# A change to a kernel

A Trainium2 kernel in Tile. Each change is traced through the code before it is run; then its result is given, and at the end why.

## The inputs

From the reference program:

~~~python
D_MODEL = 1024
BATCH = 1
SEQ = 1024
DEPTH = 1
DEC_BATCH = 8
DEC_SEQ = 8
PAST_LEN = 1024
PAGE_SIZE = 128
HEAD_DIM = 64
MIX_WIDTH = D_MODEL
RW_WIDTH = MIX_WIDTH // 2
AT_WIDTH = MIX_WIDTH - RW_WIDTH
RW_HEADS = RW_WIDTH // HEAD_DIM
AT_HEADS = AT_WIDTH // HEAD_DIM
DECAY_LORA = 32
AAA_LORA = 32
GATE_LORA = 64
RW_COLS = 3 * RW_WIDTH + DECAY_LORA + AAA_LORA + GATE_LORA
IN_COLS = RW_COLS + 3 * AT_WIDTH
GN_EPS = 64e-5
RMS_EPS = 1e-6
WINDOWS = (128, 512, 2048)
DILATIONS = (1, 4, 16)
MAX_WINDOW = max(WINDOWS)
ATT_BLOCK = 128
N_GROUPS = 4
EXPERTS_PER_GROUP = 8
N_EXPERTS = N_GROUPS * EXPERTS_PER_GROUP
TOP_K = 2
D_EXPERT = 256
PLE_DIM = 256
kernel_name = 'hymba_rwkv7_dilated_alibi_hmoe_step'
~~~

The reference program's inputs, by name, type and shape:

~~~text
x_prompt: float32 [1, 1024, 1024]
x_sample: float32 [8, 8, 1024]
state_wkv: float32 [1, 8, 8, 64, 64]
state_shift: float32 [1, 8, 1664]
cache_k_win: float32 [1, 8, 1024, 8, 64]
cache_v_win: float32 [1, 8, 1024, 8, 64]
p_prompt: float32 [1, 1, 1024, 256]
p_sample: float32 [1, 8, 8, 256]
norm_mix: float32 [1, 1024]
w_in: float32 [1, 1024, 3200]
mu: float32 [1, 1664]
w0: float32 [1, 512]
w2: float32 [1, 32, 512]
a0: float32 [1, 512]
a2: float32 [1, 32, 512]
g2: float32 [1, 64, 512]
k_k: float32 [1, 512]
k_a: float32 [1, 512]
r_k: float32 [1, 8, 64]
ln_x_w: float32 [1, 512]
ln_x_b: float32 [1, 512]
attn_gain: float32 [1, 512]
w_out: float32 [1, 1024, 1024]
norm_ffn: float32 [1, 1024]
w_group: float32 [1, 1024, 4]
b_group: float32 [1, 4]
w_expert_router: float32 [1, 1024, 32]
b_expert_router: float32 [1, 32]
w_gate: float32 [1, 32, 1024, 256]
w_up: float32 [1, 32, 1024, 256]
w_down: float32 [1, 32, 256, 1024]
norm_ple: float32 [1, 1024]
w_ple: float32 [1, 256, 1024]
w_ple_gate: float32 [1, 1024, 1024]
norm_final: float32 [1024]
~~~

## The kernel

This version passes the check below. Parts that the changes do not touch are left out, as marked.

~~~python
import math
import numpy as np
from contextlib import ExitStack
import concourse.bass as bass
import concourse.tile as tile
from concourse import mybir
from concourse.bass import ds
from concourse.masks import make_identity
F32 = mybir.dt.float32
F32R = mybir.dt.float32r
F16 = mybir.dt.float16
I32 = mybir.dt.int32
# ... lines 13 to 15 left out
PSUM = bass.MemoryType.PSUM
# ... lines 17 to 20 left out
T = NP + NS
# ... lines 22 to 25 left out
TT = [(i * 128, min(128, T - i * 128)) for i in range(9)]
XB = 4
NCH = [(0, 384), (384, 384), (768, 320)]
class K:
# ... lines 30 to 32 left out
    def pool(self, name, bufs=1, space=None, side="left"):
        kw = dict(side=side, reuse_waits="tile") if space is None else dict(side=side, space=space)
        return self.tc.tile_pool(name=name, bufs=bufs, **kw)
    def split(self, hi, lo, src, lo_eng=None, hi_eng=None):
        nc = self.nc
        (hi_eng or nc.scalar).activation(hi, src, AF.Copy) if (hi_eng or nc.scalar) is nc.scalar else hi_eng.tensor_copy(hi, src)
# ... lines 39 to 41 left out
        return bass.AP(tensor=vec.tensor, offset=vec.offset, ap=[[0, 128], [1, n]])
    def rstd(self, pool, ss, n, width, eps, scale, tag):
        nc = self.nc
        ms = pool.tile([128, width], F32, tag=tag + "m", name=tag + "m")
        nc.vector.tensor_scalar(ms[:n], ss, scale, eps, op0=ALU.mult, op1=ALU.add)
# ... lines 47 to 49 left out
    def consts(self):
# ... lines 51 to 53 left out
        self.ident = c.tile([128, 128], F32, name="ident")
        make_identity(nc, self.ident)
# ... lines 56 to 76 left out
    def phase1(self):
        nc, tc, I, O = self.nc, self.tc, self.I, self.O
        with ExitStack() as es:
            P = lambda n, b=1, s=None: es.enter_context(self.pool(n, b, s))
# ... lines 81 to 86 left out
            self.ps1 = P("ps1", 3, PSUM)
            self.pt1 = pt = P("pt1", 2, PSUM)
            ex = ExitStack()
            self.xm = ex.enter_context(self.pool("xm", 2))
            self.pm1 = ex.enter_context(self.pool("pm1", 3, PSUM))
# ... lines 92 to 104 left out
            with ExitStack() as e1:
                ep = e1.enter_context(self.pool("ep"))
                for p in range(4):
                    x = []
                    for j in range(3):
# ... lines 110 to 114 left out
                        x.append(t)
# ... lines 116 to 125 left out
            nc.tensor.transpose(p[:117, 0, :], self.sh.rearrange("p a b -> p (a b)"), self.ident)
# ... lines 127 to 130 left out
    def vectors(self, c1):
# ... lines 132 to 142 left out
        nc.tensor.transpose(pv[:, 0, :121], vrow[:121, :], self.ident[:121, :121])
        nc.tensor.transpose(pv[:, 1, :20], vrow2[:20, :], self.ident[:20, :20])
# ... lines 145 to 148 left out
        nc.vector.tensor_scalar(vec2[:, 20:24], vec2[:, 4:8], -1.0, 1.0, op0=ALU.mult, op1=ALU.add)
# ... lines 150 to 153 left out
        nc.scalar.activation(self.bonr, self.bones, AF.Copy)
        self.omu = c1.tile([128, 13], F32, name="omu")
        nc.vector.tensor_scalar(self.omu, vec[:, 0:13], -1.0, 1.0, op0=ALU.mult, op1=ALU.add)
        self.mss = c1.tile([128, NB, 13], F32, name="mss")
        nc.vector.tensor_tensor(self.mss, vec[:, 17:121].rearrange("p (b t) -> p b t", b=NB),
                                vec[:, None, 0:13].to_broadcast([128, NB, 13]), op=ALU.mult)
# ... lines 160 to 162 left out
    def norm1(self, xp, sm, ahead, after):
# ... lines 164 to 170 left out
        def load(i):
            t0, n = TT[i]
# ... lines 173 to 176 left out
        def scale(i):
            n = TT[i][1]
# ... lines 179 to 187 left out
        for i, (t0, n) in enumerate(TT):
            if i + 1 < len(TT):
# ... lines 190 to 192 left out
            if i + XB < len(TT):
                load(i + XB)
            for g in range(2):
                p = self.pt1.tile([128, 4, 128], F32, tag="tr", name="ptr")
                for k in range(4):
                    kk = 4 * g + k
                    nc.tensor.transpose(p[:, k, :n], h[:n, kk * 128:(kk + 1) * 128], self.ident[:n, :n])
                s = slice(4 * g, 4 * g + 4)
# ... lines 201 to 216 left out
    def project(self, ct, out, chunks=range(3)):
# ... lines 218 to 226 left out
        for (n0, nn) in [NCH[c] for c in chunks]:
# ... lines 228 to 233 left out
            if ct < 13:
                nc.scalar.activation(tmp[:, n0 + 1:n0 + nn + 1], p[:, :nn], AF.Copy, scale=vec[:, ct:ct + 1])
                if n0 + nn == T:
                    nc.scalar.activation(tmp[:, NP:T:8], self.mss[:, :, ct], AF.Copy)
                    o = NP - 1 - n0
                    nc.scalar.activation(self.sh[:, :, ct], p[:, o:o + 65:8], AF.Copy)
                nc.vector.scalar_tensor_tensor(out[:, n0:n0 + nn], p[:, :nn], self.omu[:, ct:ct + 1],
                                               tmp[:, n0:n0 + nn], op0=ALU.mult, op1=ALU.add)
            else:
                a = nc.scalar.activation(out[:, n0:n0 + nn], p[:, :nn], AF.Copy, scale=0.125 if ct < 17 else 1.0)
# ... lines 244 to 248 left out
    def qkv_out(self, ct, out, qp, out_i):
# ... lines 250 to 266 left out
        for g in range(3):
            tiles = TT[4 * g:4 * g + 4]
            p = self.pt1.tile([128, 4, 128], F32, tag="tr", name="ptk")
            for q, (t0, n) in enumerate(tiles):
                nc.tensor.transpose(p[:n, q, :], out[:, t0:t0 + n], self.ident)
# ... lines 272 to 276 left out
    def lora(self, lora, lp):
# ... lines 278 to 296 left out
        nc.scalar.activation(sw[64:65, :], tw[32:33, :], AF.Copy)
# ... lines 298 to 303 left out
        for (t0, n) in TT:
# ... lines 305 to 310 left out
        for j in range(4):
            aa = lp.tile([128, T], F32, tag="ag", name="aa", bufs=3)
            gg = lp.tile([128, T], F32, tag="ag", name="gg", bufs=3)
            for (n0, nn) in NCH:
                p = pm.tile([128, 512], F32, tag="m", name="pa")
# ... lines 316 to 318 left out
                p = pm.tile([128, 512], F32, tag="m", name="pg")
# ... lines 320 to 324 left out
    def rwkv_ops(self, p, xr, xk, xv, ep):
# ... lines 326 to 353 left out
        for (n0, nn) in NCH:
            pn = pm.tile([128, 512], F32, tag="m", name="pn")
            for x in (sh, sl):
                nc.tensor.matmul(pn[:, :nn], self.bonr, x[:, n0:n0 + nn], start=(x is sh), stop=(x is sl))
# ... lines 358 to 362 left out
        nc.gpsimd.tensor_scalar(k, a, vec[:, 4 + p:5 + p], vec[:, 20 + p:21 + p], op0=ALU.mult, op1=ALU.add)
# ... lines 364 to 368 left out
        for (n0, nn) in NCH:
            pb = pm.tile([128, 512], F32, tag="m", name="pb")
            for x in (sh, sl):
                nc.tensor.matmul(pb[:, :nn], self.bonr, x[:, n0:n0 + nn], start=(x is sh), stop=(x is sl))
            nc.vector.tensor_tensor(bv[:, n0:n0 + nn], pb[:, :nn], xv[:, n0:n0 + nn], op=ALU.mult)
        nc.gpsimd.tensor_scalar(bv, bv, 1.0, vec[:, 16 + p:17 + p], op0=ALU.mult, op1=ALU.add)
# ... lines 375 to 408 left out
class K2(K):
    def consts2(self, es):
        nc, I = self.nc, self.I
        c = es.enter_context(self.pool("const2", side="right"))
        self.v2 = c.tile([128, 32], F32, name="vec2")
        t = c.tile([128, 840], F32, name="cst")
        self.cst = t
        self.tri, self.tri_s = t[:, 0:128], t[:, 128:192]
        self.bones, self.mskp, self.msks, self.bm = t[:, 192:320], t[:, 320:448], t[:, 448:576], t[:, 576:584]
        self.xid = t[:, 584:840].rearrange("p (t c) -> p t c", c=8)
    def dram2(self):
        t = lambda n, s: self.dp.tile(s, F32, name=n)
        self.MX = t("MX", [8, 128, T])
        self.ABd = t("ABd", [8, 2, 2, 8, 32, 32])
        self.ABs = t("ABs", [8, 64, 64])
        self.XZ = t("XZ", [8, 64, 64])
    def pools2c(self, es):
        nc = self.nc
        self.c2 = c2 = es.enter_context(self.pool("c2", side="right"))
        self.zero = []
        def z(nm, shape):
            t = c2.tile([128] + shape, F32, name=nm)
            self.zero.append(t)
            return t
# ... lines 433 to 442 stand in the diff
        nc = self.nc
        for t in self.zero:
            m = nc.gpsimd.memset(t, 0.0)
            self.tc.add_manual_dep(m.ins, self.xg[5].ins.name, mybir.DependencyInfo(mybir.DependencyClass.Sync, mybir.DependencyReason.DATA))
        for t in self.TT:
            for q in (32, 96):
                for b in (0, 64):
                    m = nc.gpsimd.memset(t[q:q + 32, :, :, b:b + 32], 0.0)
# ... lines 451 to 458 stand in the diff
        P = lambda n, b=1, s=None: es.enter_context(self.pool(n + ("s" if smp else ""), b, s, "right"))
        if smp:
            self.kbufs = 1
            self.p2 = {"k": P("ps2", 1, PSUM)}
# ... lines 463 to 470 stand in the diff
    def nxt(self, nm):
        lst = getattr(self, nm)
        self.cnt[nm] += 1
        return lst[(self.cnt[nm] - 1) % len(lst)]
    def ps(self, name, tag="k"):
        return self.p2[tag].tile([128, 512], F32, tag=tag, name=name, bufs=self.kbufs if tag == "k" else 1)
    def phase2a(self):
        G = self.G = {}
        for u in range(EARLY):
            self.first(u)
        self.keys(0, G[0])
        self.nc.sync.dma_start(self.pc, self.PC.rearrange("q c n -> c q n"))
    def first(self, u):
        if u < 8:
            self.G[u] = self.prepA(u)
            self.solve(u, self.G[u])
    def second(self, u):
        if u < 8:
            self.prepB(u, self.G[u])
            self.join(u, self.G[u])
# ... lines 491 to 497 stand in the diff
                first(u)
        for u in range(8):
            y = self.e2.tile([128, 512], F32, tag="y", name="y", bufs=2)
            self.chain(u, G[u], y)
            first(u + 3)
            second(u + 1)
            self.epilogue(128 * u, y, 128)
        ptr = self.ps("pS")
        for p in range(4):
            nc.tensor.transpose(ptr[:, p * 128:(p + 1) * 128], self.S[:, p, :], self.ident)
        so = self.e2.tile([128, 4, 128], F32, tag="o2", name="so", bufs=2)
        nc.vector.tensor_copy(so, ptr.rearrange("p (i k) -> p i k", i=4))
        ov = O['wkv_p'].rearrange("(p h) v k -> h v p k", h=2)
        for hh in range(2):
            q = slice(hh * 64, hh * 64 + 64)
            nc.sync.dma_start(ov[hh], so[q, :, q])
    def phase2s(self):
        y = self.e2.tile([128, 512], F32, tag="y", name="y")
        G = self.prepA('s')
        self.prepB('s', G)
        self.solve_s(G)
        self.sample2(G, y)
        self.epilogue(NP, y, 64)
    def pair_load(self, dst, src, t0, nck):
        for hh in range(2):
            for c in range(nck):
                q, t = slice(hh * 64, hh * 64 + 64), t0 + 64 * c
                self.nc.sync.dma_start(dst[q, c, :, q], src[:, q, t:t + 64].rearrange("p k t -> k p t"))
    def prepA(self, u):
# ... lines 527 to 533 stand in the diff
        c0 = 16 if smp else 2 * u
        nc.sync.dma_start(AR[:, :, 0:nck, :], self.ARd[:, :, c0:c0 + nck, :].rearrange("p k c t -> k p (c t)"))
        bb = self.nxt('bb')
        self.pair_load(bb, self.BB, t0, nck)
        G['Pc'] = self.pc[:, :, 16:24] if smp else self.pc[:, :, 2 * u:2 * u + 2]
        msk = (self.msks if smp else self.mskp)[:, None, :].to_broadcast([128, 4, 128])
        G['msk'] = msk
        for c in range(nck):
            pg = self.ps("pgb").rearrange("p (i t) -> p i t", i=4)
            for p in range(4):
                nc.tensor.matmul(pg[:, p, :], bb[:, c, p, :], AR[:, p, c, :], start=True, stop=True)
            nc.vector.tensor_tensor(LAB[:, c], pg, msk, op=ALU.mult)
        if smp:
            nc.sync.dma_start(self.ABs.rearrange("(p h) j t -> (h j) p t", h=2), LAB[:, 0, :, 0:64])
        else:
            for hh in range(2):
                for b in range(2):
                    q = hh * 64 + b * 32
                    nc.sync.dma_start(self.ABd[u, hh, b].rearrange("s j t -> j s t"),
                                      LAB[q:q + 32].rearrange("p c i t -> p (c i) t")[:, :, 32 * b:32 * b + 32])
        for c in range(nck):
            pg = self.ps("pk").rearrange("p (i t) -> p i t", i=4)
            for p in range(4):
                nc.tensor.transpose(pg[:, p, :], bb[:, c, p, :], self.ident)
            nc.scalar.activation(Bt[:, c], pg, AF.Copy)
# ... lines 559 to 563 left out
    def prepB(self, u, G):
        nc = self.nc
        smp = u == 's'
        nck, t0, n = (1, NP, 64) if smp else (2, 128 * u, 128)
        vt = G['Vt'] = self.nxt('vt')
# ... lines 569 to 571 left out
        xv = self.e2.tile([128, 4, 128], F32, tag="xv", name="xv", bufs=1 if smp else 2)
        nc.sync.dma_start(xv[:, :, 0:n], self.XV[:, :, t0:t0 + n].rearrange("p k t -> k p t"))
        for t in ("LAK", "Kt"):
            G[t] = self.chk.tile([128, nck, 4, 128], F32, tag=t, name=t)
        v4 = lambda x: x.rearrange("p (i t) -> p i t", i=4)
        for c in range(nck):
            pg = v4(self.ps("pgk"))
            for p in range(4):
                nc.tensor.matmul(pg[:, p, :], kb[:, c, p, :], G['AR'][:, p, c, :], start=True, stop=True)
            nc.scalar.activation(G['LAK'][:, c], pg, AF.Copy)
            nc.gpsimd.tensor_tensor(G['LAK'][:, c], G['LAK'][:, c], G['msk'], op=ALU.mult)
        for c in range(nck):
            pg = v4(self.ps("pk"))
            for p in range(4):
                nc.tensor.transpose(pg[:, p, :], kb[:, c, p, :], self.ident)
            nc.scalar.activation(G['Kt'][:, c], pg, AF.Copy)
        pg = v4(self.ps("pvt"))
        for p in range(4):
            nc.tensor.transpose(pg[:n, p, :], xv[:, p, 0:n], self.ident)
        for c in range(nck):
            for hh in range(2):
                q = slice(hh * 64, hh * 64 + 64)
                nc.scalar.activation(vt[q, c, :, q], pg[c * 64:c * 64 + 64, :, q], AF.Copy)
    def solve(self, u, G):
# ... lines 596 to 606 left out
        for t in range(31):
            m, c = 31 - t, t // 4 + 1
            o = tmp[:, :m * c].rearrange("p (j c) -> p j c", c=c)
            nc.vector.tensor_tensor(o, At[:, t, t + 1:32][:, :, None].to_broadcast([128, m, c]),
                                    X[:, t, None, 0:c].to_broadcast([128, m, c]), op=ALU.mult)
            nc.vector.tensor_tensor(X[:, t + 1:32, 0:c], X[:, t + 1:32, 0:c], o, op=ALU.add)
        G['X'] = X
    def join(self, u, G):
        nc, sv, X = self.nc, self.sv, G['X']
        TT = G['TT'] = self.TT[u % 2]
# ... lines 617 to 622 left out
        for q in range(2):
            for hh in range(2):
                for b in range(2):
                    d, r = 64 * q + 32 * b, hh * 64 + b * 32
                    nc.scalar.activation(TT[d:d + 32, :, :, r:r + 32], rv[r:r + 32, :, q], AF.Copy)
        X2 = sv.tile([128, 8, 32], F32, tag="X2", name="X2")
        px = self.ps("px")
        for hh in range(2):
            q0, q1 = hh * 64, hh * 64 + 32
            for s in range(8):
                nc.tensor.matmul(px[q1:q1 + 32, s * 32:s * 32 + 32], G['LAB'][q0:q0 + 32, s // 4, s % 4, 32:64],
# ... lines 634 to 637 left out
        for hh in range(2):
            q1 = hh * 64 + 32
            px = self.ps("px2")[:, 0:128].rearrange("p (c i k) -> p c i k", c=2, i=2)
# ... lines 641 to 644 left out
            for q in range(2):
                nc.vector.tensor_copy(TT[64 * q:64 * q + 32, :, :, q1:q1 + 32], px[64 * q:64 * q + 32])
    def solve_s(self, G):
        nc, sv = self.nc, self.sv
        A8 = sv.tile([64, 8, 8], F32, tag="A8", name="A8")
        X8 = sv.tile([64, 8, 8], F32, tag="X8", name="X8")
        XT8 = sv.tile([64, 8, 8], F32, tag="XT8", name="XT8")
        tmp = sv.tile([64, 64], F32, tag="t8", name="t8")
        diag = lambda d, s: bass.AP(tensor=d.tensor, offset=d[s].offset, ap=[[520, 8], [64, 8], [1, 8]])
        for s in range(8):
            nc.sync.dma_start(A8[8 * s:8 * s + 8], diag(self.ABs, s))
        nc.gpsimd.memset(X8, 0.0)
        nc.gpsimd.memset(X8.rearrange("p a b -> p (a b)")[:, 0:64:9], 1.0)
        for t in range(1, 8):
            o = tmp[:, :t * t].rearrange("p (c j) -> p c j", j=t)
            nc.vector.tensor_tensor(o, A8[:, 0:t, t][:, None, :].to_broadcast([64, t, t]),
                                    X8[:, 0:t, 0:t].rearrange("p j c -> p c j"), op=ALU.mult)
            nc.vector.tensor_reduce(X8[:, t, 0:t], o, axis=AX.X, op=ALU.add)
        nc.vector.tensor_copy(XT8, X8.rearrange("p t c -> p c t"))
        z = sv.tile([128, 8, 64], F32, tag="tms", name="z8", bufs=2)
        nc.gpsimd.memset(z, 0.0)
        nc.sync.dma_start(self.XZ.rearrange("s m k -> m s k"), z[0:64])
        for s in range(8):
            nc.sync.dma_start(diag(self.XZ, s), XT8[8 * s:8 * s + 8])
        TT = G['TT'] = sv.tile([64, 8, 64], F32, tag="TTs", name="TTs")
        nc.sync.dma_start(TT, self.XZ.rearrange("s m k -> m s k"))
    def chain(self, u, G, y):
# ... lines 672 to 709 stand in the diff
        e2, sv = self.e2, self.sv
        sv_ = I['state_wkv'][0].rearrange("(c d) h v k -> d h v c k", d=2)
        ov = O['wkv_s'].rearrange("(c d) h v k -> d h v c k", d=2)
        for p in range(4):
            s0 = sv.tile([128, 4, 128], F32, tag="s0s", name="s0s", bufs=4)
            for d in range(2):
                for hh in range(2):
                    nc.sync.dma_start(s0[d * 64:d * 64 + 64, :, hh * 64:hh * 64 + 64], sv_[d, 2 * p + hh])
            pt = self.ps("pst")
            for b4 in range(4):
                nc.tensor.transpose(pt[:, b4 * 128:(b4 + 1) * 128], s0[:, b4, :], self.ident)
            ST = sv.tile([128, 8, 64], F32, tag="ST", name="ST", bufs=2)
            nc.scalar.activation(ST, pt.rearrange("p (b v) -> p b v", v=64), AF.Copy)
            wy = sv.tile([128, 128], F32, tag="wys", name="wys", bufs=2)
            for hh in range(2):
                q = slice(hh * 64, hh * 64 + 64)
                pb = self.ps("pws").rearrange("p (b v) -> p b v", v=64)
                nc.tensor.matmul(pb, G['AR'][q, p, 0, :], ST[q], start=True, stop=True)
                t = sv.tile([128, 8, 64], F32, tag="tms", name="tms", bufs=2)
                nc.vector.tensor_tensor(t, pb, self.bm[:, :, None].to_broadcast([128, 8, 64]), op=ALU.mult)
                nc.vector.tensor_reduce(wy[:, q], t.rearrange("p b v -> p v b"), axis=AX.X, op=ALU.add)
            pa = self.ps("pas")
            nc.tensor.matmul(pa[:, :128], G['LAK'][:, 0, p, :], G['Vt'][:, 0, p, :], start=True, stop=True)
            nc.vector.tensor_tensor(wy, wy, pa[:, :128], op=ALU.add)
            pu = self.ps("pus")
            nc.tensor.matmul(pu[:, :128], G['TT'][:, 2 * p:2 * p + 2, :].rearrange("m h k -> m (h k)"), wy[0:64, :], start=True, stop=True)
            u = sv.tile([128, 128], F32, tag="us", name="us", bufs=2)
            nc.vector.tensor_tensor(u, pu[:, :128], self.bones, op=ALU.mult)
            py = self.ps("pys")
            nc.tensor.matmul(py[64:128, :128], G['LAB'][:, 0, p, 64:128], u, start=True, stop=True)
            nc.vector.tensor_tensor(y[0:64, p * 128:(p + 1) * 128], py[64:128, :128], wy[64:128, :], op=ALU.add)
            s1 = self.ps("s1s").rearrange("p (b v) -> p b v", v=64)
            for j, (src, lhs) in enumerate(((G['Vt'][:, 0, p, :], G['Kt']), (u, G['Bt']))):
                ux = sv.tile([128, 8, 64], F32, tag="tms", name="ux", bufs=2)
                for hh in range(2):
                    q = slice(hh * 64, hh * 64 + 64)
                    nc.gpsimd.tensor_tensor(ux[q], src[q, None, q].to_broadcast([64, 8, 64]),
                                            self.bm[q, :, None].to_broadcast([64, 8, 64]), op=ALU.mult)
                nc.tensor.matmul(s1, lhs[:, 0, p, :], ux, start=(j == 0), stop=(j == 1))
            nc.vector.tensor_tensor(ST, s1, ST, op=ALU.add)
            nc.gpsimd.tensor_tensor(ST, ST, G['Pc'][:, p, :, None].to_broadcast([128, 8, 64]), op=ALU.mult)
            pt = self.ps("pso")
            for b4 in range(4):
                nc.tensor.transpose(pt[:, b4 * 128:(b4 + 1) * 128], ST[:, 2 * b4:2 * b4 + 2, :].rearrange("p b v -> p (b v)"), self.ident)
            so = sv.tile([128, 4, 128], F32, tag="sos", name="sos")
            nc.scalar.activation(so, pt.rearrange("p (b k) -> p b k", k=128), AF.Copy)
# ... lines 756 to 758 left out
    def epilogue(self, t0, y, n):
        nc, vec, sv, e2 = self.nc, self.v2, self.sv, self.e2
        yv = y[:n].rearrange("p (h v) -> p h v", v=64)
        mu = sv.tile([128, 8], F32, tag="mu", name="mug", bufs=2)
        nc.vector.tensor_reduce(mu[:n], yv, axis=AX.X, op=ALU.add)
        nc.gpsimd.tensor_scalar(mu[:n], mu[:n], 1.0 / 64, None, op0=ALU.mult)
        nc.gpsimd.tensor_tensor(yv, yv, mu[:n, :, None].to_broadcast([n, 8, 64]), op=ALU.subtract)
        o = e2.tile([128, 4, 128], F32, tag="o2", name="o2", bufs=2)
# ... lines 767 to 769 left out
        nc.vector.tensor_reduce(va[:n], sq[:n], axis=AX.X, op=ALU.add)
        r = self.rstd(sv, va[:n], n, 8, 64e-5, 1.0 / 64, "gn")
        nc.gpsimd.tensor_tensor(yv, yv, r[:n, :, None].to_broadcast([n, 8, 64]), op=ALU.mult)
        gb = e2.tile([128, 2, 4, 128], F32, tag="gb", name="gb")
        for j, src in enumerate((self.BV, self.GG)):
            nc.sync.dma_start(gb[:, j, :, :n], src[:, :, t0:t0 + n].rearrange("p k t -> k p t"))
        pt = self.ps("pyt").rearrange("p (i t) -> p i t", i=4)
        for p in range(4):
            nc.tensor.transpose(pt[:, p, :n], y[:n, p * 128:(p + 1) * 128], self.ident[:n, :n])
        o = e2.tile([128, 4, 128], F32, tag="o2", name="o2", bufs=2)
        for p in range(4):
            nc.vector.scalar_tensor_tensor(o[:, p, :n], pt[:, p, :n], vec[:, 12 + p:13 + p], gb[:, 0, p, :n], op0=ALU.mult, op1=ALU.add)
# ... lines 782 to 802 left out
class K3(K2):
    def dram3(self):
        self.ATS = self.dp.tile([NS, 512], F32, name="ATS")
    def attn_out(self, pool, X, at, n, i0, gat, tags=("asq", "an", "ao"), bufs=1, w=512):
# ... lines 807 to 809 left out
        ss = pool.tile([128, 1], F32, tag="ass", name="ass", bufs=2)
        nc.scalar.activation(sq[:n], at[:n], AF.Square, accum_out=ss[:n])
        r = self.rstd(pool, ss[:n], n, 1, 1e-6, 1.0 / 512, "ar")
        an = t(1)
        nc.vector.scalar_tensor_tensor(an[:n], at[:n], r[:n], gat[:n], op0=ALU.mult, op1=ALU.mult)
        p = X()
        for k in range(4):
            nc.tensor.transpose(p[:, k, :n], an[:n, k * 128:(k + 1) * 128], self.ident[:n, :n])
        o = t(2).rearrange("p (k t) -> p k t", t=128)
        nc.scalar.activation(o[:, :, :n], p[:, :, :n], AF.Copy)
        return nc.sync.dma_start(self.MX[4:8, :, i0:i0 + n].rearrange("k p t -> p k t"), o[:, :, :n])
    def hidden(self):
        self.pools2a(self.ecs)
        self.phase2a()
    def phase123(self):
        ec, e2 = ExitStack(), ExitStack()
        es = self.ecs = ExitStack()
        self.consts2(ec)
        self.pools2c(ec)
        self.phase1()
        with ExitStack() as ea:
            with es:
                self.pools2(es)
                self.phase2()
# ... lines 834 to 840 stand in the diff
            self.phase2s()
            def then():
                e2.close()
                ec.close()
                self.ahead()
            self.phase3([(0, 5, 8), (1, 0, 8), (2, 0, 8), (3, 0, 8)], 3, (3, 2, 1, 1), {AHEAD: then})
    def ahead(self):
        pass
    def setup_s(self, es):
        c3 = es.enter_context(self.pool("c3", side="left"))
        self.gat = c3.tile([128, 512], F32, name="gat")
        self.nc.sync.dma_start(self.gat, self.bcast_row(self.I['attn_gain'], 512))
        self.os = c3.tile([128, 8, 128], F32, name="os")
    def setup(self, es):
        c3 = es.enter_context(self.pool("c3b", side="left"))
        self.at = c3.tile([128, 8, 512], F32, name="at")
        self.qk = es.enter_context(self.pool("qk3", 2, side="left"))
        self.heads = {}
    def head(self, h, ia, ib):
        if (h, ia) in self.heads:
            return
        nc, w = self.nc, 128 * ib
        dup = lambda x, r, step, a, b: bass.AP(tensor=x.tensor, offset=x[0, r:r + 1, a:a + 1].offset, ap=[[step, 2], [NP, 64], [1, b - a]])
# ... lines 864 to 884 left out
    def phase3(self, pairs, depth, banks, hooks={}):
        nc, tc, I, O = self.nc, self.tc, self.I, self.O
        gat, at = self.gat, self.at
        with ExitStack() as es:
            P = lambda n, b=1, s=None: es.enter_context(self.pool(f"{n}{len(pairs)}", b, s, "left"))
            w3 = P("w3", 2)
            s3 = P("s3", 6)
            if pairs[-1][0] < 3:
                pa = P("pa3", 1, PSUM)
            else:
                pa = self.pa = self.es.enter_context(self.pool("pa3", 1, PSUM, "left"))
            ps_ = lambda t, n: pa.tile([128, 512], F32, tag="SToX"[n], name=t, bufs=banks[n])
            S = lambda: ps_("pS", 0)
# ... lines 898 to 904 left out
            for p, ia, ib in pairs:
# ... lines 906 to 908 left out
                for hh in range(2):
                    h = 2 * p + hh
                    r = slice(hh * 64, hh * 64 + 64)
# ... lines 912 to 921 left out
                    for i in range(ia, ib):
# ... lines 923 to 926 left out
                        for c0 in range(0, nb * 128, 512):
                            n = min(512, nb * 128 - c0)
                            ps = S()
                            for a in range(2):
                                nc.tensor.matmul(ps[:, :n], q[:, a, i * 128:(i + 1) * 128], k[:, c0:c0 + n], start=(a == 0), stop=(a == 1))
                            m = s3.tile([128, 1], F32, tag=f"m{c0}", name="m")
                            bo = 128 * (7 - i) + c0
                            nc.vector.tensor_tensor_reduce(s[:, c0:c0 + n], ps[:, :n], bias[:, bo:bo + n], 1.0, -3e38,
                                                           ALU.add, ALU.max, m)
                            ms.append(m)
# ... lines 937 to 949 left out
                        for b0 in range(0, nb, 4):
                            m = min(4, nb - b0)
                            px = X()
                            for b in range(m):
                                nc.tensor.transpose(px[:, b, :], s[:, (b0 + b) * 128:(b0 + b + 1) * 128], self.ident)
                            if b0:
                                nc.vector.tensor_copy(pt[:, b0:b0 + m, :], px[:, :m, :])
                            else:
                                nc.scalar.activation(pt[:, b0:b0 + m, :], px[:, :m, :], AF.Copy)
                        for b in range(nb):
                            nc.tensor.matmul(po, pt[:, b, :], v[:, b, :], start=(b == 0), stop=(b == nb - 1))
                        nc.vector.tensor_scalar(at[:, i, h * 64:h * 64 + 64], po[:, r], rd, None, op0=ALU.mult)
                        if hh == 0:
                            continue
                        if p == 3 and i > 0:
                            self.attn_out(w3, X2, at[:, i - 1, :], 128, i * 128 - 128, gat)
            if pairs[-1][0] == 3:
                self.attn_out(w3, X2, at[:, 7, :], 128, 896, gat)
    def phase3s(self):
        nc, tc, I, O = self.nc, self.tc, self.I, self.O
        ck, cv = I['cache_k_win'][0].rearrange("b t h d -> b t (h d)"), I['cache_v_win'][0].rearrange("b t h d -> b t (h d)")
        with ExitStack() as es:
            P = lambda n, b=1, s=None: es.enter_context(self.pool(n, b, s, "left"))
            c3 = P("c3s")
# ... lines 974 to 980 stand in the diff
            qs = c3.tile([128, 4, NS], F32, name="qs")
            ks = c3.tile([128, 4, NS], F32, name="ks")
            nc.sync.dma_start(qs, self.QT.rearrange("k p t -> p k t"))
            nc.sync.dma_start(ks, self.KT.rearrange("k p t -> p k t"))
            qb = c3.tile([128, 8, 4, 32], F32, name="qb")
            nc.gpsimd.memset(qb, 0.0)
            for hh in range(2):
                r = slice(hh * 64, hh * 64 + 64)
                nc.gpsimd.tensor_copy(qb[r, :, :, hh * 8:hh * 8 + 8], qs[r].rearrange("p k (b t) -> p b k t", t=8))
            for b in range(8):
                vs = w3.tile([8, 512], F32, tag="vs", name="vs", bufs=2)
                nc.sync.dma_start(vs, self.VS[8 * b:8 * b + 8, :])
                kt, vc, ms = [], [], []
                s = w3.tile([128, 776], F32, tag="s", name="ss3", bufs=2)
                for j in range(6):
                    for x, nm, src in ((kt, "kc", ck), (vc, "vc", cv)):
                        t = w3.tile([128, 512], F32, tag=nm, name=nm, bufs=7 if nm == "kc" else 9)
                        x.append(t)
                        s0 = src[b, 256 * j:256 * j + 256, :].rearrange("(m r) c -> m r c", r=16)[:, 0:8, :] if j < 2 else \
                            src[b, 128 * j + 256:128 * j + 384, :]
                        nc.sync.dma_start(t, s0)
                    px = X()
                    for p in range(4):
                        nc.tensor.transpose(px[:, p, :], kt[j][:, p * 128:(p + 1) * 128], self.ident)
                    kt[j] = w3.tile([128, 4, 128], F32, tag="kt", name="kts", bufs=4)
                    nc.scalar.activation(kt[j], px, AF.Copy)
                    c0, n = (512, 264) if j > 3 else (0, 512)
                    if j in (0, 4):
                        ps = S()
                    for p in range(4):
                        nc.tensor.matmul(ps[32 * p:32 * p + 32, 128 * j - c0:128 * j - c0 + 128], qb[:, b, p, :], kt[j][:, p, :],
                                         start=True, stop=True)
                    if j == 5:
                        for p in range(4):
                            nc.tensor.matmul(ps[32 * p:32 * p + 32, 256:264], qb[:, b, p, :], ks[:, p, b * 8:b * 8 + 8], start=True, stop=True)
                    if j in (3, 5):
                        m = s3.tile([128, 1], F32, tag=f"m{c0}", name="mS")
                        nc.vector.tensor_tensor_reduce(s[:, c0:c0 + n], ps[:, 0:n], sb[:, c0:c0 + n], 1.0, -3e38, ALU.add, ALU.max, m)
                        ms.append(m)
# ... lines 1020 to 1026 left out
                for j0, m in ((0, 4), (4, 3)):
                    px = X()
                    for j in range(m):
                        n = 8 if j0 + j == 6 else 128
                        nc.tensor.transpose(px[:n, j, :], s[:, (j0 + j) * 128:(j0 + j) * 128 + n], self.ident)
                    m = min(m, 6 - j0)
                    nc.scalar.activation(pt[:, j0:j0 + m, :], px[:, :m, :], AF.Copy)
                nc.vector.tensor_copy(pt[:8, 6, :], px[:8, 2, :])
                po = X()[:, 0, :]
                for j in range(7):
                    for p in range(4):
                        o = slice(32 * p, 32 * p + 32)
# ... lines 1039 to 1058 left out
class K4(K3):
# ... lines 1060 to 1065 left out
    def ahead(self):
        P = lambda n, b=1: self.es.enter_context(self.pool(n, b, None, "right"))
# ... lines 1068 to 1074 left out
        nc.vector.tensor_tensor(wr, wr, gfc[:, :, None].to_broadcast([128, KC, 36]), op=ALU.mult)
# ... lines 1076 to 1087 left out
    def pools4(self, es):
        P = lambda n, b=1, s=None: es.enter_context(self.pool(n, b, s, "right"))
        self.wr.append(P("wrb", 2))
# ... lines 1091 to 1095 left out
        self.ps = P("ps4", 1, PSUM)
        self.ng = 0
        self.moe_fns()
    def pst(self, tag):
        t, bufs = dict(y=("S", 3), t=("T", 2), h=("X", 1), g=("o", 1))[tag]
        pool = self.pa
        if tag == "g":
            self.ng += 1
            if self.ng % 2 == 0:
                pool = self.ps
        return pool.tile([128, 512], F32, tag=t, name="p4" + tag, bufs=bufs)
    def hold(self, d, after):
        if after is not None:
            self.tc.add_manual_dep(d.ins, after.ins.name, mybir.DependencyInfo(mybir.DependencyClass.Sync, mybir.DependencyReason.DATA))
    def load_w(self, j, after=(None, None), part=(0, 1)):
        nc, I = self.nc, self.I
        r = self.W.setdefault(j, [])
        for g in part:
# ... lines 1114 to 1121 left out
            r.append(t)
    def split_w(self, j, q, eng=None, after=None):
# ... lines 1124 to 1126 left out
        self.W[j][0].append(t[0])
        self.W[j][1].append(t[1])
        o = slice(2 * (q % 2), 2 * (q % 2) + 2)
        self.hold(self.split(t[0], t[1], self.W[j][2][q // 2][:, o], lo_eng=eng), after)
    def load_d(self, j, after=None):
# ... lines 1132 to 1145 left out
    def mm3(self, p, a, b, k0, k1, kn, c=slice(0, 512)):
# ... lines 1147 to 1150 left out
    def phase4(self):
        with ExitStack() as es:
            self.phase4_(es.enter_context(self.pool("p4", side="right")))
        self.dr.append(self.es.enter_context(self.pool("drc", 2, side="right")))
        self.moe_start()
    def phase4_(self, p4):
# ... lines 1157 to 1180 left out
        M, X, R = {}, {}, {}
        nt = len(TT)
        o = ORD
        xa = self.wr[0].tile([128, 2, D], F32, tag="r", name="xa")
        def load(i):
            t0, n = TT[i]
# ... lines 1187 to 1190 left out
        def parts(i):
            n = TT[i][1]
# ... lines 1193 to 1197 left out
        def proj(i, j):
            n = TT[i][1]
            c = slice(512 * j, 512 * j + 512)
            p = self.pst("y")
            self.mm3(p[:n], M[i], self.W[j - 2], 0, KC, KC)
            return nc.vector.tensor_tensor(X[i][:n, c], p[:n], X[i][:n, c], op=ALU.add)
        def norm(i):
            t0, n = TT[i]
# ... lines 1206 to 1213 left out
        def logits(i, last=False):
            n = TT[i][1]
            x2 = X[i]
            ht = self.w2.tile([128, KC, 128], F32, tag="t5", name="ht")
            for g in range(2):
                p = self.pst("t").rearrange("p (a b) -> p a b", b=128)
                for k in range(4):
                    nc.tensor.transpose(p[:, k, :n], x2[:n, (4 * g + k) * 128:(4 * g + k + 1) * 128], self.ident[:n, :n])
                if last and g:
                    nc.vector.tensor_copy(ht[:, 4 * g:4 * g + 4, :n], p[:, :, :n])
                else:
                    nc.scalar.activation(ht[:, 4 * g:4 * g + 4, :n], p[:, :, :n], AF.Copy)
            if last:
# ... lines 1227 to 1230 left out
            nc.vector.scalar_tensor_tensor(lgs[:n, POS[i], :], p[:n], R.pop(i)[:n], rb[:n], op0=ALU.mult, op1=ALU.add)
        def route(i0, nb):
            V = lambda t, *w, dt=F32: p4.tile([128] + list(w), dt, tag=t, name="r" + t)
            B = lambda x, *w: x.to_broadcast([128] + list(w))
            tt, lg = nc.vector.tensor_tensor, lgs[:, i0:i0 + nb, :]
            def first_max(src, w, iota, tag):
# ... lines 1237 to 1239 left out
                nc.vector.scalar_tensor_tensor(ix, ix, -64.0, B(iota[:, None, :], nb, w), op0=ALU.mult, op1=ALU.add)
# ... lines 1241 to 1249 left out
            nc.vector.tensor_reduce(se, t48.rearrange("p t g e -> p t e g"), axis=AX.X, op=ALU.add)
            v1, o1 = first_max(se, 8, i8, "a")
            nc.vector.scalar_tensor_tensor(se, o1, NEG, se, op0=ALU.mult, op1=ALU.add)
            v2, o2 = first_max(se, 8, i8, "b")
            OH, mm = V("OH", 2, nb, 32), V("mm", nb, 32, dt=F16)
# ... lines 1255 to 1257 left out
            tt(mm, OH[:, 0], OH[:, 1], op=ALU.add)
            p = self.pst("h")[:, 0:nb * 32].rearrange("p (t e) -> p t e", e=32)
            N = [TT[ORD[i0 + t]][1] for t in range(nb)]
            for t in range(nb):
                nc.tensor.matmul(p[:, t], ones, macc, start=(t == 0), stop=False, skip_group_check=True)
                for s in range(t):
                    nc.tensor.matmul(p[:, t], ones[:N[s]], mm[:N[s], s], start=False, stop=False, skip_group_check=True)
                nc.tensor.matmul(p[:, t], tri[:N[t]], mm[:N[t], t], start=False, stop=True, skip_group_check=True)
# ... lines 1266 to 1268 left out
            nc.vector.tensor_reduce(rk, tmp, axis=AX.X, op=ALU.add)
# ... lines 1270 to 1273 left out
            for t in range(nb):
                for a in range(2):
                    nc.tensor.matmul(pidx[:CAP, 0:NE], ro[:N[t], a, t], te[:N[t], a, t], start=(i0 == 0 and t == 0 and a == 0),
                                     stop=(i0 + t == nt - 1 and a == 1), skip_group_check=True)
            for t in range(nb):
                tt(macc[:N[t]], macc[:N[t]], mm[:N[t], t], op=ALU.add)
            tt(tmp, OH, B(ist[:, None, None, :], 2, nb, 32), op=ALU.mult)
            nc.vector.tensor_reduce(e0, tmp, axis=AX.X, op=ALU.add)
            w = self.wgt[:, i0:i0 + nb, :].rearrange("p t a -> p a t")
            nc.vector.scalar_tensor_tensor(self.slot[:, i0:i0 + nb, :].rearrange("p t a -> p a t"), rk, CAP - 1.0, e0,
                                           op0=ALU.min, op1=ALU.add)
# ... lines 1285 to 1287 left out
            nc.vector.tensor_reduce(gs, ge, axis=AX.X, op=ALU.add)
            nc.vector.scalar_tensor_tensor(gs, dv, 1.0, gs, op0=ALU.add, op1=ALU.mult)
# ... lines 1290 to 1327 left out
    def embed(self):
# ... lines 1329 to 1334 left out
        def trans(j):
# ... lines 1336 to 1339 left out
            for q in range(m):
                src = pes[:, 2 * j + q // 2] if j < 4 else pe8[:n]
                nc.tensor.transpose(p[:, q, :n], src[:, (q % 2) * 128:(q % 2) * 128 + 128], self.ident[:n, :n])
# ... lines 1343 to 1345 left out
        for i, (t0, n) in enumerate(TT):
# ... lines 1347 to 1350 left out
            for j in range(2):
                c = slice(512 * j, 512 * j + 512)
# ... lines 1353 to 1356 left out
                else:
                    nc.scalar.activation(o[:n, c], p[:n], AF.Copy)
            nc.scalar.dma_start(self.PL[t0:t0 + n, :], o[:n])
    def moe_fns(self):
# ... lines 1361 to 1367 left out
        def xt(e):
# ... lines 1369 to 1371 left out
            for g in range(2):
                p = self.pst("t").rearrange("p (a b) -> p a b", b=128)
                for k in range(4):
                    nc.tensor.transpose(p[:, k, :n], x[:n, (4 * g + k) * 128:(4 * g + k + 1) * 128], self.ident[:n, :n])
                s = slice(4 * g, 4 * g + 4)
# ... lines 1377 to 1388 left out
        def ht(e):
# ... lines 1390 to 1393 left out
            for k in range(2):
                nc.tensor.transpose(p[:, k, :n], h[:n, k * 128:(k + 1) * 128], self.ident[:n, :n])
            self.split(hh[:, :, :n], hl[:, :, :n], p[:, 0:2, :n])
            HT[e] = (hh[:, :, :n], hl[:, :, :n])
        def down(e):
            y = wk.tile([128, D], F32, tag="t3", name="y5") if e % 3 < 2 else self.w2.tile([128, D], F32, tag="t5", name="y5")
            for j in range(2):
                c = slice(512 * j, 512 * j + 512)
                p = self.pst("y")
                self.mm3(p[:n], HT[e], self.Dn[e], 0, 2, 2, c)
                if j:
                    nc.scalar.activation(y[:n, c], p[:n], AF.Copy)
# ... lines 1406 to 1457 left out
    def overflow(self, e):
# ... lines 1459 to 1472 left out
        with tc.If(nmax > CAP):
            with tc.For_i(0, NE, 1) as e:
                nc.vector.tensor_scalar(ef, ef, float(CAP), None, op0=ALU.add)
# ... lines 1476 to 1478 left out
    def overflow_expert(self, g, d, ef, e):
        nc, I, wk, r4 = self.nc, self.I, self.wk, self.r4
        V = lambda t, w: r4.tile([128, w], F32, name="v" + t, tag=t, bufs=1)
# ... lines 1482 to 1487 left out
        for i, (t0, n) in enumerate(TT):
# ... lines 1489 to 1493 left out
            nc.vector.tensor_reduce(w[:n], t[:n], axis=AX.X, op=ALU.add)
            xt = self.w2.tile([128, KC, 128], F32, tag="t5", name="oxt")
            for a in range(2):
                p = self.pst("t").rearrange("p (a b) -> p a b", b=128)
                for k in range(4):
                    nc.tensor.transpose(p[:, k, :n], x[:n, (4 * a + k) * 128:(4 * a + k + 1) * 128], self.ident[:n, :n])
# ... lines 1500 to 1512 left out
            for k in range(2):
                nc.tensor.transpose(p[:, k, :n], h[:n, k * 128:(k + 1) * 128], self.ident[:n, :n])
            nc.vector.tensor_copy(ht[:, :, :n], p[:, 0:2, :n])
            for c in range(2):
                q = slice(512 * c, 512 * c + 512)
# ... lines 1518 to 1520 left out
                nc.vector.scalar_tensor_tensor(x2[:n, q], p[:n], w[:n], x2[:n, q], op0=ALU.mult, op1=ALU.add)
            nc.sync.dma_start(self.X2[t0:t0 + n, :], x2[:n])
    def phase6(self):
# ... lines 1524 to 1528 left out
        def load(i):
            t0, n = TT[i]
            nc.sync.dma_start(xs[i % 4][:n], self.X2[t0:t0 + n, :])
            Y[i] = []
            for a in range(2):
# ... lines 1534 to 1536 left out
                Y[i].append(y)
            return d
        def norm(i):
            t0, n = TT[i]
            x = xs[i % 4]
            for a, y in enumerate(Y.pop(i)):
                nc.vector.scalar_tensor_tensor(x[:n], y[:n], self.wgt[:n, POS[i], a:a + 1], x[:n], op0=ALU.mult, op1=ALU.add)
# ... lines 1544 to 1548 left out
        def trans(i):
            t0, n = TT[i]
# ... lines 1551 to 1553 left out
            for g in range(2):
                p = self.pst("t").rearrange("p (a b) -> p a b", b=128)
                for k in range(4):
                    nc.tensor.transpose(p[:, k, :n], hp[:n, (4 * g + k) * 128:(4 * g + k + 1) * 128], self.ident[:n, :n])
                self.split(hh[:, 4 * g:4 * g + 4, :n], hl[:, 4 * g:4 * g + 4, :n], p[:, :, :n])
            HH[i] = (hh[:, :, :n], hl[:, :, :n])
        def gate(i, j):
            n = TT[i][1]
# ... lines 1562 to 1564 left out
        def mix(i):
            t0, n = TT[i]
            x, pe, sq = xs[i % 4], SQ[i][:, 0], SQ[i][:, 1]
            nc.vector.tensor_tensor(sq[:n], pe[:n], sq[:n], op=ALU.mult)
            nc.vector.tensor_tensor(x[:n], x[:n], sq[:n], op=ALU.add)
# ... lines 1570 to 1572 left out
        def out(i, r):
            t0, n = TT[i]
# ... lines 1575 to 1578 left out
        def finish(i, j):
            t0, n = TT[i]
            c = slice(512 * j, 512 * j + 512)
            x, pe, sq = xs[i % 4][:n, c], SQ[i][:n, 0, c], SQ[i][:n, 1, c]
            nc.vector.tensor_tensor(sq, pe, sq, op=ALU.mult)
            nc.vector.tensor_tensor(x, x, sq, op=ALU.add)
# ... lines 1585 to 1589 left out
            if j:
                nc.vector.tensor_tensor(ss[:, 0:1], ss[:, 0:1], ss[:, 1:2], op=ALU.add)
                r = self.rstd(r4, ss[:, 0:1], n, 1, 1e-6, 1.0 / D, "r4")
                o = od[:, i % 2]
                nc.scalar.activation(o[:n, 0:512], SQ[i][:n, 0, 0:512], AF.Copy, scale=r[:n])
# ... lines 1595 to 1597 left out
        nt = len(TT)
        if True:
# ... lines 1600 to 1618 left out
            for i in range(nt + 1):
                if i < nt:
                    t0, n = TT[i]
# ... lines 1622 to 1679 left out
~~~

## The check

Each version is built for the chip and then run in the instruction-level simulator with its race detector on. The run must end, and the outputs must be finite and agree with the reference within bounds. A version can fail by a data race, a semaphore race, a deadlock, NaN or inf, wrong values, a read of memory that it has not written, or a refusal by the build. The simulator fills memory that was never written with NaN and refuses most reads of bytes that still belong to an earlier tile. Tile gives a tile its slot at its first write; tiles of one tag take their slots in the order in which the code first writes them, while other ready work may be reordered; a deadlock over slots is found when the kernel is built.

## Change 1, to the kernel above

~~~diff
--- before.py
+++ after.py
@@ -433,10 +433,8 @@
         self.bb = [z(f"bb{i}", [2, 4, 128]) for i in range(1)]
         self.kb = [z(f"kb{i}", [2, 4, 128]) for i in range(1)]
         self.vt = [z(f"vt{i}", [2, 4, 128]) for i in range(2)]
-        self.wz = [z(f"w{q}", [2, 128]) for q in range(2)]
-        self.uz = [z(f"u{i}", [4, 128]) for i in range(2)]
+        self.uh = [z(f"u{i}", [4, 2, 128]) for i in range(2)]
         self.TT = [c2.tile([128, 2, 2, 128], F32, name=f"TT{i}") for i in range(2)]
-        self.S0 = z("S0", [4, 128])
         self.pc = c2.tile([128, 4, 24], F32, name="pc2")
         self.cnt = dict(kb=0, bb=0, vt=0)
     def fill(self):
@@ -451,8 +449,8 @@
                     self.tc.add_manual_dep(m.ins, self.xg[5].ins.name, mybir.DependencyInfo(mybir.DependencyClass.Sync, mybir.DependencyReason.DATA))
     def pools2a(self, es):
         P = lambda n, b=1, s=None: es.enter_context(self.pool(n, b, s, "right"))
-        self.kbufs = 2
-        self.p2 = {"k": P("ps2k", 2, PSUM)}
+        self.kbufs = 3
+        self.p2 = {"k": P("ps2k", 3, PSUM)}
         self.sv = P("sv")
         self.ch = [P("cha", 2)]
     def pools2(self, es, smp=False):
@@ -463,8 +461,8 @@
             self.sv = P("sv")
             self.ch = [P("cha")]
         else:
-            self.p2["wy"] = self.p2["pu"] = P("ps2w", 1, PSUM)
-            self.ch.append(P("chb", 2))
+            self.p2["wy"] = self.p2["s1"] = P("ps2w", 1, PSUM)
+            self.ch.append(P("chb"))
             self.st = P("st", 2)
         self.chk = P("chk", 1 if smp else 2)
         self.e2 = P("e2")
@@ -491,7 +489,7 @@
     def phase2(self):
         nc, O = self.nc, self.O
         G, first, second = self.G, self.first, self.second
-        self.S = self.S0
+        self.S = None
         with self.tc.high_priority():
             second(0)
             for u in range(EARLY, 3):
@@ -527,7 +525,7 @@
         nc = self.nc
         smp = u == 's'
         nck, t0, n = (1, NP, 64) if smp else (2, 128 * u, 128)
-        ch = self.ch[0 if smp else u // 2 % 2]
+        ch = self.ch[0 if smp else u % 3 // 2]
         R = lambda t: ch.tile([128, nck, 4, 128], F32, tag=t, name=t)
         G = dict(AR=ch.tile([128, 4, nck, 128], F32, tag="AR", name="AR"), LAB=R("LAB"), Bt=R("Bt"))
         AR, LAB, Bt = G['AR'], G['LAB'], G['Bt']
@@ -672,38 +670,52 @@
         nc, e2 = self.nc, self.e2
         v4 = lambda x: x.rearrange("p (i v) -> p i v", i=4)
         AR, LAB, LAK, Bt, Kt, Vt, TT, Pc = (G[x] for x in ('AR', 'LAB', 'LAK', 'Bt', 'Kt', 'Vt', 'TT', 'Pc'))
+        mm = lambda o, a, b, first, last: nc.tensor.matmul(o, a, b, start=first, stop=last, skip_group_check=True)
         for c in range(2):
             S = self.S
-            wy, pu = v4(self.ps("wy", "wy")), v4(self.ps("pu", "pu"))
-            uu = self.uz[c]
+            uh = self.uh[c]
+            wa = e2.tile([128, 2, 2, 128], F32, tag="wa", name="wa")
+            pa = v4(self.ps("pat"))
+            for i in range(2):
+                nc.tensor.transpose(pa[:, i, :], AR[:, i:4:2, c, 0:64], self.ident)
+            nc.scalar.activation(wa[:, :, 1], pa[:, 0:2], AF.Copy)
+            wy = v4(self.ps("wy", "wy"))
             for p in range(4):
-                nc.tensor.matmul(wy[:, p, :], LAK[:, c, p, :], Vt[:, c, p, :], start=(p == 0), stop=False, skip_group_check=True)
+                mm(wy[:, p, :], LAK[:, c, p, :], Vt[:, c, p, :], p == 0, False)
+            nc.scalar.activation(wa[0:64, :, 0], wy[0:64, 0:2], AF.Copy)
+            nc.vector.tensor_copy(wa[64:128, :, 0], wy[0:64, 2:4])
+            for q in range(2):
+                h = slice(64 * q, 64 * q + 64)
+                pu = self.ps("pu").rearrange("p (i s v) -> p i s v", i=2, s=2)
+                for i in range(2):
+                    nc.tensor.matmul(pu[:, i], TT[h, c, i, :], wa[h, i], start=True, stop=True)
+                o = uh[:, 2 * q:2 * q + 2]
+                nc.scalar.activation(o[0:64, :, :, 0:64], pu[0:64, :, :, 0:64], AF.Copy)
+                nc.vector.tensor_copy(o[64:128, :, :, 64:128], pu[64:128, :, :, 64:128])
+            pg, pq = v4(self.ps("pg")), self.ps("pq")[:, 0:256].rearrange("p (i t) -> p i t", i=4)
             for p in range(4):
-                nc.tensor.matmul(wy[:, p, :], AR[:, p, c, :], S[:, p, :], start=False, stop=True, skip_group_check=True)
-            s0 = e2.tile([128, 4, 128], F32, tag="s0", name="s0")
-            nc.gpsimd.tensor_tensor(s0, S, Pc[:, :, c:c + 1].to_broadcast([128, 4, 128]), op=ALU.mult)
-            for q in range(2):
-                h64 = slice(64 * q, 64 * q + 64)
-                w = self.wz[q]
-                if q == 0:
-                    nc.scalar.activation(w[h64], wy[0:64, 0:2], AF.Copy)
-                else:
-                    nc.vector.tensor_copy(w[h64], wy[0:64, 2:4])
-                for i in range(2):
-                    nc.tensor.matmul(pu[:, 2 * q + i, :], TT[:, c, i, :], w[:, i, :], start=True, stop=True)
-                nc.scalar.activation(uu[0:64, 2 * q:2 * q + 2, 0:64], pu[0:64, 2 * q:2 * q + 2, 0:64], AF.Copy)
-                nc.vector.tensor_copy(uu[64:128, 2 * q:2 * q + 2, 64:128], pu[64:128, 2 * q:2 * q + 2, 64:128])
+                nc.tensor.matmul(pg[:, p, :], uh[:, p, 1], Bt[:, c, p, :], start=True, stop=True)
+            for p in range(4):
+                nc.tensor.matmul(pq[:, p, :], uh[:, p, 1], LAB[:, c, p, 64:128], start=True, stop=True)
+            s1 = v4(self.ps("s1", "s1"))
+            for p in range(4):
+                mm(s1[:, p, :], Kt[:, c, p, :], Vt[:, c, p, :], p == 0, False)
+            for p in range(4):
+                mm(s1[:, p, :], Bt[:, c, p, :], uh[:, p, 0], False, S is None)
+            for p in range(4):
+                mm(wy[64:128, p, :], LAB[:, c, p, 64:128], uh[:, p, 0], False, S is None)
+            if S is not None:
+                mt = e2.tile([128, 4, 128], F32, tag="mt", name="mt", bufs=2)
+                qt = e2.tile([128, 4, 64], F32, tag="qt", name="qt", bufs=2)
+                nc.vector.tensor_tensor(mt, pg, self.ident[:, None, :].to_broadcast([128, 4, 128]), op=ALU.add)
+                nc.vector.tensor_tensor(qt, pq, AR[:, :, c, 64:128], op=ALU.add)
+                for p in range(4):
+                    mm(s1[:, p, :], mt[:, p, :], S[:, p, :], False, True)
+                for p in range(4):
+                    mm(wy[64:128, p, :], qt[:, p, :], S[:, p, :], False, True)
             sn = self.st.tile([128, 4, 128], F32, tag="S", name="S")
-            s1 = v4(self.ps("s1", "pu"))
-            for p in range(4):
-                nc.tensor.matmul(s1[:, p, :], Kt[:, c, p, :], Vt[:, c, p, :], start=(p == 0), stop=False, skip_group_check=True)
-            for p in range(4):
-                nc.tensor.matmul(s1[:, p, :], Bt[:, c, p, :], uu[:, p, :], start=False, stop=True, skip_group_check=True)
-            for p in range(4):
-                nc.vector.scalar_tensor_tensor(sn[:, p, :], s1[:, p, :], Pc[:, p, c:c + 1], s0[:, p, :], op0=ALU.mult, op1=ALU.add)
+            nc.vector.tensor_tensor(sn, s1, Pc[:, :, c:c + 1].to_broadcast([128, 4, 128]), op=ALU.mult)
             self.S = sn
-            for p in range(4):
-                nc.tensor.matmul(wy[64:128, p, :], LAB[:, c, p, 64:128], uu[:, p, :], start=False, stop=True, skip_group_check=True)
             nc.scalar.activation(y[c * 64:c * 64 + 64, :], wy[64:128].rearrange("p i v -> p (i v)"), AF.Copy)
     def sample2(self, G, y):
         nc, I, O = self.nc, self.I, self.O
@@ -834,7 +846,7 @@
                 self.setup_s(ea)
                 self.phase3s()
                 self.setup(ea)
-                self.phase3([(0, 0, 5)], 3, (1, 1, 2, 0))
+                self.phase3([(0, 0, 5)], 3, (1, 1, 1, 0))
             for h in range(2):
                 self.head(h, 5, 8)
             self.pools2(e2, smp=True)
@@ -974,7 +986,7 @@
             w3 = P("w3s")
             s3 = P("s3s", 3)
             pa = P("pa3s", 1, PSUM)
-            S = lambda: pa.tile([128, 512], F32, tag="S", name="pss", bufs=2)
+            S = lambda: pa.tile([128, 512], F32, tag="S", name="pss", bufs=1)
             X = lambda: pa.tile([128, 4, 128], F32, tag="t", name="pxs", bufs=2)
             sb = c3.tile([128, 776], F32, name="sb")
             nc.sync.dma_start(sb, I['sbias'])
~~~

### Trace

**Step 1. Inventory.**
- `pools2c`: `wz`, `uz` and `S0` go; `uh` arrives, two zeroed `[128,4,2,128]` tiles.
- `pools2a`: tag `k` goes from 2 to 3 PSUM banks.
- `pools2`: the tags of `ps2w` become `wy` and `s1` (`pu` moves to `k`); `chb` drops from 2 slots to 1.
- `phase2`: `self.S = None`.
- `prepA`: the pool index becomes `u % 3 // 2`.
- `chain`: rewritten; new tiles `wa`, `mt`, `qt` in `e2`, and `pat`, `pu`, `pg`, `pq` in tag `k`.
- `phase123`: banks `(1,1,2,0)` become `(1,1,1,0)`.
- `phase3s`: tag `S` goes from 2 slots to 1.

**Step 2. PSUM total.** Phase 2 holds `k` 3, `wy` 1 and `s1` 1, which is 5. Beside it `phase3s` holds S 1 and t 2, and `phase3` holds 1+1+1; both totals are 8, the chip's count. In `phase1`, `ps1` 3, `pt1` 2 and `pm1` 3 already make 8. The three banks of `ps2k` fit exactly if `ex` has closed, releasing `pm1`. The line that calls `hidden` is left out, so the place of that close is not shown.

**Step 3. Fewer banks for attention.** In `phase3s` the tile made at j=0 is last read by the reduction at j=3, and the next `S()` is at j=4. One slot is released before it is needed. In `phase3` with pairs `(0,0,5)`, `po` is accumulated, then read by `tensor_scalar` into `at`, once per i; printed code never holds two. `X2` is reached only under `p == 3`, so its zero count is unused. No cycle is seen.

**Step 4. SBUF.** `uh` is 8 KiB against 4 for `uz`; `wz` (2) and `S0` (2) go, so `c2` is level. `e2` loses `s0` (2) and gains `wa` 2, `mt` 4 and `qt` 2, net +6. One `chb` slot holds at least AR, LAB and Bt, 4 KiB each, so 12 are returned. Phase 2's total falls.

**Step 5. The ch ring.** The index gives u=0,1 to `cha`, 2 to `chb`, 3,4 to `cha`, 5 to `chb`, and 6,7 to `cha`. Call order is `chain(u)`, then `first(u + 3)`. At u=0, block 3 takes the slot of 0, already read out by `chain(0)`. At u=1, block 4 takes that of 1. At u=2, block 5 takes the single `chb` slot of 2. At u=4, block 7 takes the slot of 4. Each wait is on an earlier chain, so the ring closes. During `phase2a` only `cha` exists; the old index also required `EARLY` ≤ 2 there, and the new one gives 0 for u=0,1. Whether the opening lines of `solve` choose a `ch` pool by another formula is left out.

**Step 6. Is the algebra the same?** The old update has w = A·S + LAKᵀV, u = Tw, and new state Pc·(S + KᵀV + Bᵀu). Set U0 = T·LAKᵀV and H = T·A, so u = U0 + H·S. `pg` uses stationary `uh[:, p, 1]` = H and moving `Bt`, giving HᵀB. `mt` = I + HᵀB, and as stationary it yields S + BᵀHS. `s1` then holds KᵀV + BᵀU0 + S + BᵀHS, and multiplying by `Pc` gives the old state. For y, `qt` = R + Hᵀ·LAB, so `qtᵀS` = RᵀS + LABᵀHS; `LAB·uh[:, p, 0]` and the LAK rows 64..127 are already in `wy`. Both agree.

**Step 7. Layout of wa.** For i=0, `AR[:, i:4:2, c, 0:64]` takes pairs 0 and 2, 2×64 columns; transposed, rows 0..63 are pair 0 and 64..127 pair 2. For i=1 they are pairs 1 and 3. The solve uses rows 64q with index i for pair 2q+i, so q=1, i=1 is pair 3: correct. The V part puts `wy[0:64, 0:2]` in rows 0..63 and `wy[0:64, 2:4]` in rows 64..127, the same map. All of `wa` is written before `pu` reads it.

**Step 8. Does K=64 lose anything?** Formerly K was 128 and `w` had the other half zero, so the halves `TT[h]` suffice. Rows 0..31 of `TT` get their diagonal blocks from `join`'s activations and the 32-column blocks from its `tensor_copy`; the lower-left blocks are zeroed in `fill` over `q in (32, 96)`. Nothing in a half is unwritten.

**Step 9. uh zero blocks.** `z` appends `uh` to `self.zero`, and `fill` memsets every entry. Chain writes only rows 0..63 columns 0..63 and rows 64..127 columns 64..127, for both s. The off-diagonal stays 0 through later reuse.

**Step 10. Accumulation bits.** In `wy` only p=0 starts, and its 128-row output clears the bank in all four quadrants; p=1..3 overwrite at clear bits. Later products into `wy[64:128]` add, since quadrants 2 and 3 have the bits set. `s1` starts likewise. In `pu`, i=1 starts again and clears i=0's bits, but nothing accumulates there afterwards. `wy[0:64]` is read before any stop; the Trainium skill's PSUM page permits a synchronised read of a partial sum and gives `last_mm` no effect, and `skip_group_check=True` is given.

**Step 11. Bank conflicts.** ACT and DVE read `wy[0:64]` in the same bank; both belong to one Tile tile, whose same-bank accesses by two engines are ordered. The two K=64 row tiles write `pu` for q=0 and q=1, which are two `k` tiles, and two live tiles never share a bank. That meets the row-tile warning of that page.

**Step 12. Slots of k.** Per chunk the order is pat, pu0, pu1, pg, pq. `pg` waits for the `wa` copy; `pq` waits for `pu0`'s two copies. Both waits precede them in code and need no later tile. At u=0, c=0 `pg` and `pq` are written and not read, which only releases them. `wy` of c=1 waits for the y copy, which follows `qt` and the last products; all are upstream. No cycle.

**Step 13. First trip and last.** With `S` None, `self.ident` and `AR` are not added, and the stop falls on the U0 products; state 0 makes that exact. From c=1 on, `S` is `sn`. `st` has two slots: the new `sn` takes the one of two chunks ago, whose readers are done. After u=7 `self.S` is the last `sn`, read by `ptr`.

**Step 14. Operand legality.** `mt`, `qt` and `sn` each have one PSUM input. `pu[:, i]` has 256 fp32 columns, inside a bank. The odd one is the transpose's input with two free dimensions of unequal step, [2,64], not mergeable; other printed transposes flatten theirs. An engine operand is a start plus step/count pairs, so the chip can express it. Whether the builder checks that shape is not shown.

**Step 15. Weighing.** No printed line yields a race, an unwritten read or a wrong value. The riskiest new access is the transpose of `AR[:, i:4:2, c, 0:64]`, whose 128 columns match `pa[:, i, :]` and the later row map. What remains is a build refusal there, or a space refusal in `phase1`. The forecast is a pass.

Verdict before the run: it passes the check (chance of passing: 77 in 100).

### Result

The version was refused by the build.

~~~text
AssertionError: matmul: the stationary operand (lhsT) lowers to [[1024, 128], [512, 2], [1, 64]], which must be a [K, M] pattern with exactly one free dimension (got 3 dims including the partition dim); slice or rearrange lhsT so its free dims merge (the compiler back end: "RHS AP can only have one free dimension")
  line 1661, in build: k.phase123()
  line 845, in phase123: self.phase2()
  line 499, in phase2: self.chain(u, G[u], y)
  line 680, in chain: nc.tensor.transpose(pa[:, i, :], AR[:, i:4:2, c, 0:64], self.ident)
~~~

## Trying a fix

Step 14 flagged this operand. In the message, [1024, 128] is the partitions of `AR`, [512, 2] the pairs taken by `i:4:2`, and [1, 64] the columns. The repair makes one product per pair, each stationary slice keeping one free dimension and landing on its own 64 rows of `pa`.

~~~diff
--- before.py
+++ after.py
@@ -678,5 +678,6 @@
             pa = v4(self.ps("pat"))
             for i in range(2):
-                nc.tensor.transpose(pa[:, i, :], AR[:, i:4:2, c, 0:64], self.ident)
+                for j in range(2):
+                    nc.tensor.matmul(pa[64 * j:64 * j + 64, i, :], AR[:, i + 2 * j, c, 0:64], self.ident, start=True, stop=True)
             nc.scalar.activation(wa[:, :, 1], pa[:, 0:2], AF.Copy)
             wy = v4(self.ps("wy", "wy"))
~~~

Each stationary operand is now 64 adjacent columns, and pairs `i` and `i + 2` land on rows 0..63 and 64..127, as `wa` needs. Products into rows 64..127 are already used for `py`. The other stationary operands in `chain` have one free dimension. No tile or bank is added. The main risk is a fault that the refusal hid, such as the read of `wy[0:64]` before any stop or a slot cycle. Chance of passing: 73 in 100.

The patched version passed the check.

The run confirms that four 64-column products against `self.ident` build, and that the rest of the change, the early read of `wy[0:64]` included, meets the check; the patched version was not run on a chip. The patch cures the fault and keeps the whole design. It gives up only the two full-width transposes for four plain products. The printed code shows no second place to mend.

## Why change 1 failed

Outside the DoubleRow modes, a stationary operand of a matmul or transpose needs a `[K, M]` pattern with one free dimension; two merge where the outer step equals the inner step times the inner count. The rule comes from the message, which quotes the compiler back end. The old `chain` kept to it by using `AR[:, p, c, :]`, one pair at a time, as stationary operand.

On a chip. The build refuses this version, so no program exists and nothing reaches a chip.

The trace in hindsight. Step 14 reached the exact operand and drew a wrong inference about it. It called "two free dimensions of unequal step, [2,64], not mergeable" and then argued that an engine operand is a start plus step/count pairs, "so the chip can express it". That general encoding was taken as covering a stationary operand, which has a narrower rule. Step 14 did leave the builder's check as not shown, and step 15 ranked this transpose as the riskiest access and named a build refusal there among what remained, yet it still forecast a pass.

The printed code gave a warning. In `sample2`, a transpose's input and a stationary operand are flattened: `ST[:, 2 * b4:2 * b4 + 2, :].rearrange("p b v -> p (b v)")` and `G['TT'][:, 2 * p:2 * p + 2, :].rearrange("m h k -> m (h k)")`. The slice `AR[:, i:4:2, c, 0:64]` could not be flattened so. Step 14 noticed the flattening but took no rule from it.

Step 6's algebra and step 7's layout map hold; the patched version keeps that layout and passes.

To carry over. When a change feeds a new slice to a transpose or matmul as the stationary operand, write out its step/count pairs and check that the free dimensions merge into one; those of `AR[:, i:4:2, c, 0:64]`, with an outer step of 512 over an inner run of 64 at step 1, do not.
